# A change to a kernel

A Trainium2 kernel in raw Bass. Each change is traced through the code before it is run; then its result is given, and at the end why.

## The inputs

From the reference program:

~~~python
D_MODEL = 1024
BATCH = 1
SEQ = 512
DEPTH = 2
DEC_BATCH = 8
DEC_SEQ = 8
PAST_LEN = 2048
PAGE_SIZE = 128
N_A = DEPTH // 2
N_B = DEPTH - N_A
CONV_WIDTH = 31
D_FF = 4 * D_MODEL
PLE_DIM = 256
N_HEADS = 8
QK_NOPE = 128
QK_ROPE = 64
V_HEAD = 128
KV_LORA = 512
Q_LORA = 768
ROPE_THETA = 10000.0
Q_BLOCK = 128
EPS = 1e-6
SM_SCALE = (QK_NOPE + QK_ROPE) ** -0.5
kernel_name = 'yoco_conformer_mla_decoder_step'
_drawn_inputs = setup_inputs
def setup_inputs(seed: int = 0) -> dict:
    key = jax.random.key(seed)
    ks = iter(jax.random.split(key, 48))
    def nrm(shape, scale):
        return jax.random.normal(next(ks), shape, jnp.float32) * scale
    def gain(shape):
        return 1.0 + nrm(shape, 0.05)
    n_pages = PAST_LEN // PAGE_SIZE
    n_used = DEC_BATCH * n_pages
    n_phys = n_used + n_used // 4
    page_table = jax.random.permutation(next(ks), n_phys)[:n_used].reshape(DEC_BATCH, n_pages).astype(jnp.int32)
    return {
        'x_prompt': nrm((BATCH, SEQ, D_MODEL), 1.0),
        'x_sample': nrm((DEC_BATCH, DEC_SEQ, D_MODEL), 1.0),
        'state_conv': nrm((N_A, DEC_BATCH, CONV_WIDTH - 1, D_MODEL), 1.0),
        'cache_kv_latent': nrm((n_phys, PAGE_SIZE, KV_LORA), 1.0),
        'cache_k_rope': nrm((n_phys, PAGE_SIZE, QK_ROPE), 1.0),
        'page_table': page_table,
        'p_prompt': nrm((DEPTH, BATCH, SEQ, PLE_DIM), 1.0),
        'p_sample': nrm((DEPTH, DEC_BATCH, DEC_SEQ, PLE_DIM), 1.0),
        'norm_mix_pre': gain((DEPTH, D_MODEL)),
        'norm_mix_post': gain((DEPTH, D_MODEL)),
        'norm_ff_pre': gain((DEPTH, D_MODEL)),
        'norm_ff_post': gain((DEPTH, D_MODEL)),
        'conv_pw1': nrm((N_A, D_MODEL, 2 * D_MODEL), D_MODEL ** -0.5),
        'conv_dw': nrm((N_A, CONV_WIDTH, D_MODEL), CONV_WIDTH ** -0.5),
        'conv_dw_bias': nrm((N_A, D_MODEL), 0.01),
        'conv_ln_g': gain((N_A, D_MODEL)),
        'conv_ln_b': nrm((N_A, D_MODEL), 0.01),
        'conv_pw2': nrm((N_A, D_MODEL, D_MODEL), D_MODEL ** -0.5),
        'kv_in_norm': gain((D_MODEL,)),
        'w_dkv': nrm((D_MODEL, KV_LORA + QK_ROPE), D_MODEL ** -0.5),
        'kv_norm': gain((KV_LORA,)),
        'w_uk': nrm((KV_LORA, N_HEADS, QK_NOPE), KV_LORA ** -0.5),
        'w_uv': nrm((KV_LORA, N_HEADS, V_HEAD), KV_LORA ** -0.5),
        'w_dq': nrm((N_B, D_MODEL, Q_LORA), D_MODEL ** -0.5),
        'q_norm': gain((N_B, Q_LORA)),
        'w_uq': nrm((N_B, Q_LORA, N_HEADS * (QK_NOPE + QK_ROPE)), Q_LORA ** -0.5),
        'w_o': nrm((N_B, N_HEADS * V_HEAD, D_MODEL), (N_HEADS * V_HEAD) ** -0.5),
        'w_up': nrm((DEPTH, D_MODEL, D_FF), D_MODEL ** -0.5),
        'w_down': nrm((DEPTH, D_FF, D_MODEL), D_FF ** -0.5),
        'ple_proj': nrm((DEPTH, PLE_DIM, D_MODEL), PLE_DIM ** -0.5),
        'ple_gate': nrm((DEPTH, D_MODEL, D_MODEL), D_MODEL ** -0.5),
    }
def setup_inputs(seed=0):
    import zlib
    import numpy as np
    out = dict(_drawn_inputs(seed))
    spreads = {}
    factors = {'conv_dw_bias': 2.947, 'conv_ln_b': 6.042}
    for name, (base, spread) in spreads.items():
        noise = np.random.default_rng([zlib.crc32(name.encode()), seed]).standard_normal(out[name].shape)
        drawn = base * np.exp(spread * noise) if base else spread * noise
        out[name] = __import__('jax').numpy.asarray(drawn.astype(out[name].dtype))
    for name, factor in factors.items():
        out[name] = (out[name] * factor).astype(out[name].dtype)
    return out
~~~

## The kernel

This version passes the check below. Parts that the changes do not touch are left out, as marked.

~~~python
from contextlib import ExitStack
import numpy as np
import concourse.bass as bass
from concourse import mybir
F32 = mybir.dt.float32
F32R = mybir.dt.float32r
I32 = mybir.dt.int32
ACT = mybir.ActivationFunctionType
ALU = mybir.AluOpType
AX = mybir.AxisListType
P = 128
D = 1024
KT = D // P
TP, TS = 512, 64
T = TP + TS
H = T // 2
NS, TQ = 8, 8
# ... lines 18 to 29 left out
PLE = 256
NH, DN, DR, DV = 8, 128, 64, 128
CL, QL = 512, 768
# ... lines 33 to 36 left out
RING, WRING = 4, 4
SLOT = 4 * (CL + DR)
WSLOT, WPART = 2048, 1024
VP = TP + CW - 1
VSQ = TQ + CW - 1
VW = VP + NS * VSQ
class Order:
    def __init__(self, keys):
        self.at = {k: n + 1 for n, k in enumerate(keys)}
    def __call__(self, *key):
# ... lines 47 to 53 stand in the diff
PARTS, KIND = [], []
_d = _u = 0
for _n, _s, _k, _t, _parts in PHASES:
    RAW0[_n], DENSE0[_n], UNIT0[_n] = len(PARTS), _d, _u
# ... lines 58 to 80 left out
DENSE = [(g, k, j) for g, (k, j) in enumerate(KIND) if k not in ("cache", "uv")]
PART0, PART_AT = [], []
# ... lines 83 to 95 left out
TILES = {p: [(h, j, t) for g in groups for h in range(2) for j in g for t in range(slab_tiles(p, j))]
# ... lines 97 to 104 left out
        for n, (_, j, t) in enumerate(tiles):
# ... lines 106 to 118 left out
LANDED = [16 * sum(PARTS[g % RING:g + 1:RING]) for g in range(len(PARTS))]
# ... lines 120 to 137 left out
SQ = Order(SQ_KEYS)
# ... lines 139 to 141 left out
SUMS = [("x0", 0), ("x0", 1), ("lv", 0), ("y0", 0), ("lv", 1), ("y0", 1), ("x1", 0), ("m0", 0), ("x1", 1), ("m0", 1)] + LATER
ROOT = RSTD = Order(SUMS)
SCALED_BY_INPUT = ("m0", "m1", "ck", "cq")
ROW = Order([(s, h) for s, h in SUMS if s in SCALED_BY_INPUT])
SPLITS = [("x0", 0, KT), ("x0", 1, KT), ("sw", 0, KT), ("ff0", 0, KT), ("sw", 1, KT), ("ff0", 1, KT)] + \
    [(v, h, n) for v, n in (("g0", KT), ("kv", KT), ("mx", KT), ("cq", QL // P), ("o", NH), ("ff1", KT), ("g1", KT))
     for h in range(2)]
A = Order([(v, h, m) for v, h, n in SPLITS for m in range(n)])
# ... lines 150 to 163 left out
BANKS = 4
# ... lines 165 to 177 left out
def decoder_step(nc, io):
    with ExitStack() as ctx:
        def sb(name, shape, dt=F32):
            return ctx.enter_context(nc.sbuf_tensor(name, shape, dt))
        def sem(name):
            return ctx.enter_context(nc.semaphore(name))
        PS = ctx.enter_context(nc.psum_tensor("bank", [P, 8, 512], F32))
        bank = [PS[:, i, :] for i in range(8)]
        X = sb("X", [P, KT, T])
        AH, AL = sb("AH", [P, KT, T], F32R), sb("AL", [P, KT, T], F32R)
        with nc.sbuf_tensor("STAGE", [P, 3 * D], F32) as STAGE:
            pass
        with nc.sbuf_tensor("TURNED", [P, 18, 256], F32) as TURNED:
# ... lines 191 to 199 stand in the diff
            pass
        R2 = sb("R2", [P, 2, H])
# ... lines 202 to 204 left out
        ident, ones = sb("ident", [P, P]), sb("ones", [P, P])
# ... lines 206 to 209 left out
        with nc.sbuf_tensor("MORE", [P, 5 * PLE + 4 * WPART], F32R) as MORE:
            pass
        S = sb("S", [P, 8064])
# ... lines 213 to 226 left out
        KRZ = [S[:, 5184:5696], S[:, 2304:2816]]
        QLAT = S[:, 2880:4928].rearrange("p (s c q) -> p s c q", s=NS, c=4)
        CS = S[:, 4928:5184].rearrange("p (c t) -> p c t", c=4)
        QRS = [S[:, 5184:5696], R1[:, :, :].rearrange("p a b -> p (a b)")[:, 0:TP]]
        Q4 = [S[:, 1152 * e:1152 * e + 1152].rearrange("p (b q) -> p b q", b=18) for e in range(2)]
# ... lines 232 to 238 stand in the diff
        kv_stage = S[:, 4160:4736]
        kT = sq[:, :, :].rearrange("p a b -> p (a b)")[:, 0:TP]
        vn = root[:, :, :].rearrange("p a b -> p (a b)")[:, 0:TP]
# ... lines 242 to 248 left out
        landed = [sem(f"landed{i}") for i in range(RING)]
        hi_done, lo_done, pe_read_raw = sem("hi_done"), sem("lo_done"), sem("pe_read_raw")
        unit_done, bank_free = sem("unit_done"), sem("bank_free")
# ... lines 252 to 256 left out
        a_hi, a_lo, x_done, cq_scaled = sem("a_hi"), sem("a_lo"), sem("x_done"), sem("cq_scaled")
# ... lines 258 to 283 left out
        conv_step, v_done, gate_sig = sem("conv_step"), sem("v_done"), sem("gate_sig")
# ... lines 285 to 296 left out
        relu_done, u_hi, u_lo = sem("relu_done"), sem("u_hi"), sem("u_lo")
# ... lines 298 to 307 left out
        gain_of = {"x0": "mix_pre0", "ff0": "ff_pre0", "g0": None, "kv": "kv_in", "mx": "mix_pre1",
                   "cq": None, "ff1": "ff_pre1", "g1": None, "sw": None}
# ... lines 310 to 336 stand in the diff
        s_mm, s_masked, s_max, s_exp, s_rec, p_ready = (sem("s_mm"), sem("s_masked"), sem("s_max"), sem("s_exp"),
                                                        sem("s_rec"), sem("p_ready"))
# ... lines 339 to 345 stand in the diff
            sem("new_mm"), sem("csn_set"), sem("sm_step"), sem("exp_done"), sem("spt_mm"),
            sem("spt_c"), sem("out_mm"), sem("lat_out"))
        out_done = sem("out_done")
        dve_step, dup_set, zeroed = sem("dve_step"), sem("dup_set"), sem("zeroed")
        uv_natural, uv_turned = sem("uv_natural"), sem("uv_turned")
        qrs_mm, qrs_c, uv_mm, y_turned, y_copied_v, y_copied_a = (sem("qrs_mm"), sem("qrs_c"), sem("uv_mm"),
                                                                  sem("y_turned"), sem("y_copied_v"), sem("y_copied_a"))
# ... lines 353 to 362 stand in the diff
                sp.wait_ge(table_in, 16)
                sp.sem_clear(table_in)
            def page(n):
                return sp.value_load(table[0:1, n:n + 1], min_val=0, max_val=io["cache_kv_latent"].shape[0] - 1)
            def load_latents(u, s, pages):
                dst = half_pages(u, s).rearrange("p (a c) -> p a c", a=1)
                for q in range(4):
                    sp.dma_start(dst[32 * q:32 * q + 32],
                                 io["cache_kv_latent"].rearrange("n (p k) c -> p n (k c)", k=4)[:, bass.ds(pages[q], 1)])\
                        .then_inc(half_landed(u, s)[0], 16)
            def load_ropes(u, s, pages):
                dst = half_ropes(u, s).rearrange("p (a c) -> p a c", a=1)
                for q in range(4):
                    sp.dma_start(dst[32 * q:32 * q + 32],
                                 io["cache_k_rope"].rearrange("n (p k) c -> p n (k c)", k=4)[:, bass.ds(pages[q], 1)])\
                        .then_inc(half_landed(u, s)[0], 16)
# ... lines 379 to 407 stand in the diff
                    for k in (2 * e, 2 * e + 1):
                        pages = [page(8 * (k % 2) + q) for q in range(8)]
                        sp.wait_ge(unit_read, 4 * i + k - 3)
                        sp.wait_ge(ones_set, 1)
                        for s in range(2):
                            load_latents(k, s, pages[4 * s:4 * s + 4])
                            load_ropes(k, s, pages[4 * s:4 * s + 4])
        @block.sync
        def _(sp):
            def slot(g, a, b):
                return RAW[:, g % RING, a:b]
# ... lines 419 to 425 stand in the diff
                    return
                if kind == "kvh":
                    sp.wait_ge(pe_read_raw, j + 1)
                sp.wait_ge(lo_done, PART0[DENSE0[kind] + j + 1])
# ... lines 430 to 530 left out
            for j in range(4):
                g = RAW0["kvh"] + j
                free(g)
                for n, w in enumerate((io["w_uk"], io["w_uv"])):
                    sp.dma_start(slot(g, 1024 * n, 1024 * n + 1024).rearrange("p (k n) -> p k n", k=4),
                                 w.rearrange("(k p) h n -> p k (h n)", p=P)[:, :, 256 * j:256 * j + 256])\
                        .then_inc(landed[g % RING], 16)
            sp.wait_ge(rstd_done, RSTD("cq", 1))
# ... lines 539 to 545 stand in the diff
                sp.dma_start(slot(g, 0, WSLOT).rearrange("p (k n) -> p k n", k=4),
                             io["w_uv"].rearrange("(k p) h n -> p k (h n)", p=P)[:, :, 512 * j:512 * j + 512])\
                    .then_inc(landed[g % RING], 16)
            dense("wob", io["w_o"][0], KT, 256, 2)
            sp.wait_ge(a_lo, A("o", 1, NH - 1))
# ... lines 551 to 562 left out
        SN, PN = scratch[0:64, 0:64], scratch[0:64, 64:128]
        TOP, ALPHA, PSUMS = (scratch[:, 128 + 8 * k:136 + 8 * k] for k in range(3))
        STATE = scratch[:, 152:156]
        BOTH, FACTOR, MERGE = scratch[:, 156:160], scratch[:, 160:162], scratch[:, 162:166]
        SP = flat["prod"][:, 0:TP]
        SPT, NPT = flat["root"][:, 0:TP], flat["root"][:, TP:TP + 64]
        JOIN, SWAP, TWICE = flat["scaled"][:, 320:384], flat["scaled"][:, 384:512], flat["scaled"][:, 512:576]
        tflat = taps[:, :, :].rearrange("p m c -> p (m c)")
        KZ = tflat[:, 0:2 * TS].rearrange("p (r t) -> p r t", r=2)
# ... lines 572 to 586 stand in the diff
            return col(STATE, 2 * j)
        def total_of(j):
            return col(STATE, 2 * j + 1)
# ... lines 590 to 624 left out
        def used_at(d, q):
            _, kind, j = DENSE[d]
# ... lines 627 to 630 left out
        def _(act):
            def hi_part(w):
# ... lines 633 to 635 left out
                if w >= WRING:
# ... lines 637 to 643 stand in the diff
                    hi_part(w)
            part = [PART0[DENSE0["pw2"] + 2]]
            def hi_next(n=1):
                for w in range(part[0], min(part[0] + n, len(PART_AT))):
                    hi_part(w)
                part[0] += n
            def square(st, h, m, src):
                before = prev(SQ, (st, h, m), 2)
# ... lines 652 to 1107 left out
            def exp(hd, qb):
# ... lines 1109 to 1113 left out
                nc.scalar.activation(PB[n % 2][:, 0:w], bank[4 + n % 2][:, 0:w], ACT.Exp, scale=SCALE,
                                     bias=tiny[:, c + 1:c + 2], accum_out=tiny[:, c + 2:c + 3]).then_inc(s_exp, 1)
            def pt(hd, qb):
# ... lines 1117 to 1123 left out
                nc.scalar.activation(PT[:, 0:qb + 1, qb * P:(qb + 1) * P],
                                     bank[6][:, 0:(qb + 1) * P].rearrange("p (k q) -> p k q", q=P), ACT.Copy)\
                    .then_inc(pt_used, 1)
            def head_out(hd):
# ... lines 1128 to 1140 stand in the diff
                if hd:
                    pt(hd - 1, 3)
                    head_out(hd - 1)
# ... lines 1144 to 1162 left out
            def weights(u):
                i, j = divmod(u, 2)
                act.wait_ge(sm_step, SM("bias", j) + NSM * i)
                nc.scalar.activation(SP.rearrange("p (k a j) -> p a k j", k=4, a=4),
                                     all_scores(u).rearrange("p a (k j) -> p a k j", k=4), ACT.Exp, scale=SCALE,
                                     bias=nm(j), accum_out=col(PSUMS, j)).then_inc(exp_done, 1)
                if j == 0:
                    nc.scalar.activation(PN, SN, ACT.Exp, scale=SCALE, bias=nm(0)[0:64],
                                         accum_out=col(PSUMS, 4)[0:64]).then_inc(exp_done, 1)
                else:
                    nc.scalar.activation(col(ALPHA, j), nm(j - 1), ACT.Exp, scale=-1.0, bias=nm(j))\
                        .then_inc(exp_done, 1)
            def turned_weights(u):
# ... lines 1176 to 1204 stand in the diff
            act.wait_ge(uv_turned, 1)
            nc.scalar.activation(AH[:, :, TP:T], bank[5][:, 0:512].rearrange("p (h t) -> p h t", h=NH), ACT.Copy)\
                .then_inc(a_hi, NH)
# ... lines 1208 to 1230 left out
        def _(pool):
# ... lines 1232 to 1247 left out
            def lo_next(n=1):
                for w in range(part[0], min(part[0] + n, len(PART_AT))):
                    lo_part(w)
                part[0] += n
            def add(st, h, m):
                pool.wait_ge(sq_done, SQ(st, h, m))
                src, dst = sq[:, SQ(st, h, m) % 2, :], gathered(st, h)
                if m == 0:
                    before = [k for k in SUMS[:SUMS.index((st, h))] if k[1] == h]
                    if before and st not in ("m0", "m1"):
                        pool.wait_ge(rstd_done, RSTD(*before[-1]))
                    nc.gpsimd.tensor_copy(dst, src).then_inc(acc_done, 1)
                else:
                    pool.wait_ge(acc_done, ACC(st, h, m - 1))
                    nc.gpsimd.tensor_tensor(dst, dst, src, ALU.add).then_inc(acc_done, 1)
# ... lines 1263 to 1269 stand in the diff
            pool.wait_ge(lo_done, 2)
            lo(1)
# ... lines 1272 to 1437 left out
            pool.wait_ge(lo_done, part[0])
            pool.wait_ge(rope_step, 4)
            nc.gpsimd.tensor_copy(KRZ[0][0:DR], KR[0:DR, 0:TP]).then_inc(key_halves, 1)
            pool.wait_ge(kv_turned, 5)
# ... lines 1442 to 1447 stand in the diff
        @block.vector
        def _(dve):
# ... lines 1450 to 1950 left out
            def norm(hd, qb):
                n, c = 4 * hd + qb, 4 * (qb % 2)
                dve.wait_ge(s_exp, n + 1)
                nc.vector.reciprocal(tiny[:, c + 3:c + 4], tiny[:, c + 2:c + 3]).then_inc(s_rec, 1)
                dve.wait_ge(s_rec, n + 1)
                w = (qb + 1) * P
                nc.vector.tensor_scalar(PB[n % 2][:, 0:w], PB[n % 2][:, 0:w], tiny[:, c + 3:c + 4], None,
# ... lines 1958 to 1964 stand in the diff
                    dve.wait_ge(qrs_mm, r + 1)
                    nc.vector.tensor_copy(QRS[r].rearrange("p (s h t) -> p h s t", s=NS, h=NH),
                                          bank[r][:, 0:512].rearrange("p (h s t) -> p h s t", s=NS, h=NH))\
                        .then_inc(qrs_c, 1)
# ... lines 1969 to 1983 left out
            def turn_pages(u, s):
                dve.wait_ge(*half_landed(u, s))
                if u >= 2:
                    dve.wait_ge(score_mm, u - 1)
                nc.vector.transpose(TURN[u % 2][:, 0:16, 128 * s:128 * s + 128].rearrange("p b (k j) -> p k b j", k=4),
                                    half_pages(u, s).rearrange("p (k b j) -> p k b j", k=4, b=16)).then_inc(keys_turned, 1)
            def turn_ropes(u, s):
                dve.wait_ge(*half_landed(u, s))
                nc.vector.transpose(TURN[u % 2][:, 16:18, 128 * s:128 * s + 128].rearrange("p b (k j) -> p k b j", k=4),
                                    half_ropes(u, s).rearrange("p (k b j) -> p k b j", k=4, b=2)).then_inc(keys_turned, 1)
            def step(ins):
# ... lines 1995 to 2007 stand in the diff
                dve.wait_ge(score_mm, u + 1)
                step(nc.vector.tensor_reduce(col(TOP, j), all_scores(u), AX.XY, ALU.max))
                dve.wait_ge(sm_step, SM("top", j) + NSM * i)
                if j == 0:
                    step(nc.vector.tensor_scalar(nm(0), col(TOP, 0), col(TOP, 4), -SCALE, ALU.max, ALU.mult))
                else:
                    step(nc.vector.tensor_scalar(nm(j), col(TOP, j), -SCALE, nm(j - 1), ALU.mult, ALU.min))
            def unit_sum(u):
                i, j = divmod(u, 2)
                dve.wait_ge(exp_done, 2 * u + 2)
# ... lines 2018 to 2039 stand in the diff
                gain_output(2 * i + 1)
                dve.wait_ge(merge_exp, 1 + i)
                step(nc.vector.tensor_scalar(col(MERGE, 1), col(BOTH, 3), col(FACTOR, 1), None, ALU.mult))
                dve.wait_ge(merge_step, 3 + MERGES * i)
                step(nc.vector.tensor_scalar(col(MERGE, 2), col(BOTH, 1), col(FACTOR, 0), col(MERGE, 1),
                                             ALU.mult, ALU.add))
                dve.wait_ge(merge_step, 4 + MERGES * i)
                step(nc.vector.reciprocal(col(MERGE, 3), col(MERGE, 2)))
                dve.wait_ge(merge_step, 5 + MERGES * i)
                nc.vector.tensor_scalar(JOIN, TWICE, col(FACTOR, 0), col(MERGE, 3), ALU.mult, ALU.mult)\
                    .then_inc(out_done, 1)
# ... lines 2051 to 2080 left out
            norm(hd, 2)
            turn_pages(0, 1)
            turn_ropes(0, 1)
            top(hd, 3)
# ... lines 2085 to 2124 stand in the diff
            nc.vector.tensor_tensor(AL[:, :, TP:T], bank[5][:, 0:512].rearrange("p (h t) -> p h t", h=NH),
                                    AH[:, :, TP:T].bitcast(F32), ALU.subtract).then_inc(a_lo, NH)
            after_mixer("wo", "y1", "mix_post1", "ff1")
# ... lines 2128 to 2140 left out
        def _(pe):
# ... lines 2142 to 2585 left out
            def head_out(hd):
                pe.wait_ge(pt_used, 4 * hd + 4)
                pe.wait_ge(v_used, 2 * hd + 2)
# ... lines 2589 to 2595 stand in the diff
                pe.wait_ge(dup_set, 11)
                pe.wait_ge(v_used, 2 * NH)
                for r in range(2):
                    for h in range(NH):
# ... lines 2600 to 2651 stand in the diff
                        ins = nc.tensor.matmul(dst[g], SPT[:, k * P + 64 * g:k * P + 64 * g + 64],
# ... lines 2653 to 2666 stand in the diff
            pair_values(0, 0)
# ... lines 2668 to 2702 left out
            head_scores(hd, 3)
# ... lines 2704 to 2735 stand in the diff
                    pe.wait_ge(landed[g % RING], LANDED[g])
                for k in range(4):
                    for hd in (2 * p, 2 * p + 1):
                        a, rows64 = k * 512 + (hd % 4) * P, slice(64 * (hd % 2), 64 * (hd % 2) + 64)
# ... lines 2740 to 2789 left out
    hd = DR // 2
# ... lines 2791 to 2800 left out
def kernel(**inputs):
# ... lines 2802 to 2805 left out
    for name in _INS:
        a = np.ascontiguousarray(inputs[name])
        arrays[f"in_{name}"] = a
        io[name] = nc.dram_tensor(f"in_{name}", a.shape, mybir.dt.from_np(a.dtype), kind="ExternalInput").ap()
    arrays["in_consts"] = shape_constants()
    io["consts"] = nc.dram_tensor("in_consts", (P, 1600), F32, kind="ExternalInput").ap()
# ... lines 2812 to 2816 left out
~~~

## The check

Each version is built for the chip and then run in the instruction-level simulator with its race detector on. The run must end, and the outputs must be finite and agree with the reference within bounds. A version can fail by a data race, a semaphore race, a deadlock, NaN or inf, wrong values, a read of memory that it has not written, or a refusal by the build. The simulator fills memory that was never written with NaN and refuses most reads of bytes that still belong to an earlier tile.

## Change 1, to the kernel above

~~~diff
--- before.py
+++ after.py
@@ -47,7 +47,7 @@
         return self.at[key]
 PHASES = [("pw1", 8, KT, 2, 2), ("pw2", 4, KT, 2, 1), ("ffa", 4 * NCH, 0, 0, 1), ("pw2b", 4, KT, 2, 1),
           ("ple0", 1, 2, 8, 1), ("ffb", 4 * NCH, 0, 0, 1), ("gate0", 4, KT, 2, 1), ("dkv", 3, KT, 2, (1, 1, 2)), ("dq", 3, KT, 2, 1),
-          ("uq", 6, QL // P, 2, (2, 2, 2, 2, 4, 4)), ("kvh", 4, CL // P, 0, 2), ("cache", 16, 0, 0, 8), ("wo", 2, KT, 2, 1), ("uv", 2, CL // P, 0, 1),
+          ("uq", 6, QL // P, 2, (2, 2, 2, 2, 4, 4)), ("kvh", 4, CL // P, 0, 2), ("cache", 1, 0, 0, 0), ("wo", 2, KT, 2, 1), ("uv", 2, CL // P, 0, 1),
           ("wob", 2, KT, 2, 1),
           ("mlp1", 4 * NCH, 0, 0, 1), ("ple1", 1, 2, 8, 1), ("gate1", 4, KT, 2, 1)]
 RAW0, DENSE0, UNIT0, UNITS = {}, {}, {}, {}
@@ -191,9 +191,9 @@
             pass
         BH, BL = sb("BH", [P, FC, T], F32R), sb("BL", [P, FC, T], F32R)
         Y = sb("Y", [P, KT, T])
+        with nc.sbuf_tensor("HELD", [P, RING * SLOT + 2 * WRING * WPART], F32) as HELD:
+            pass
         RAW = sb("RAW", [P, RING, SLOT])
-        with nc.sbuf_tensor("WIDE", [P, 2, 8 * CL], F32) as WIDE:
-            pass
         WH, WL = sb("WH", [P, WRING, WPART], F32R), sb("WL", [P, WRING, WPART], F32R)
         R1 = sb("R1", [P, 2, H])
         with nc.sbuf_tensor("LATENTS", [P, 4 * TP], F32) as LATENTS:
@@ -232,7 +232,7 @@
         CK = S[:, 5696:8000].rearrange("p (c t) -> p c t", c=4)
         PT = S[:, 5696:7744].rearrange("p (k q) -> p k q", k=4)
         OUT, CSN = S[:, 5696:6208], S[:, 6208:6720]
-        ROPE_W = [S[:, 2304:2816], S[:, 6720:7232]]
+        QS = S[:, 7232:7616].rearrange("p (b q) -> p b q", b=6)
         TURN = [TURNED, yflat.rearrange("p (b k) -> p b k", b=18)]
         LATS = LATENTS[:, :].rearrange("p (c h s t) -> p c h s t", c=4, h=NH, s=NS)
         COS, SIN, ROT = S[:, 2880:3456], S[:, 3456:4032], S[:, 4032:4160]
@@ -310,27 +310,21 @@
         tokens = [(b * P, P) for b in range(4)] + [(TP, TS)]
         SLABS = {n: s for n, s, *_ in PHASES}
         KR_STEP = 7
-        SM = Order([("mask",), ("new_top",)] + [(w, j) for j in range(2) for w in ("top", "bias", "sum")])
+        SM = Order([("mask",), ("new_top",)] + [(w, j) for j in range(2) for w in ("top", "bias")] + [("sum", j) for j in range(2)])
         NSM = len(SM.at)
         UNITS2 = 2 * NS
         CHUNKS = 4
         OUTS = 3
         MERGES = 5
         Q4_LOADS = 18
-        def in_raw(u):
-            return u % 4 in (0, 3)
-        def raw_slab(u, s):
-            return 4 * (u // 4) + (0 if u % 4 == 0 else 2) + s
-        def raw_unit(slab):
-            return 4 * (slab // 4) + (0 if slab % 4 < 2 else 3)
+        UNIT_PAGES = 8 * CL
+        ROPES = [HELD[:, 4 * UNIT_PAGES:4 * UNIT_PAGES + 8 * DR], HELD[:, 4 * UNIT_PAGES + 8 * DR:4 * UNIT_PAGES + 16 * DR],
+                 S[:, 2304:2816], S[:, 6720:7232]]
         def half_pages(u, s):
-            if in_raw(u):
-                return RAW[:, (RAW0["cache"] + raw_slab(u, s)) % RING, 0:4 * CL]
-            return WIDE[:, u % 4 - 1, s * 4 * CL:(s + 1) * 4 * CL]
+            a = (u + 1) % 4 * UNIT_PAGES + s * 4 * CL
+            return HELD[:, a:a + 4 * CL]
         def half_ropes(u, s):
-            if in_raw(u):
-                return RAW[:, (RAW0["cache"] + raw_slab(u, s)) % RING, 4 * CL:SLOT]
-            return ROPE_W[u % 4 - 1][:, 256 * s:256 * s + 256]
+            return ROPES[u % 4][:, 256 * s:256 * s + 256]
         kvt_done, kvt_used, key_halves = sem("kvt_done"), sem("kvt_used"), sem("key_halves")
         v_mm, v_used, uk_mm, uk_used, ql_mm, ql_used = (sem("v_mm"), sem("v_used"), sem("uk_mm"), sem("uk_used"),
                                                         sem("ql_mm"), sem("ql_used"))
@@ -339,7 +333,8 @@
         pt_mm, pt_used, pv_mm = sem("pt_mm"), sem("pt_used"), sem("pv_mm")
         table_in, keys_turned, score_mm, unit_read, q4_in, csn_mm = (
             sem("table_in"), sem("keys_turned"), sem("score_mm"), sem("unit_read"), sem("q4_in"), sem("csn_mm"))
-        wide_in = [[sem(f"wide_in{k}{h}") for h in range(2)] for k in range(2)]
+        pages_in = [[sem(f"pages_in{k}{h}") for h in range(2)] for k in range(4)]
+        q4_set, qs_set, seen = sem("q4_set"), sem("qs_set"), sem("seen")
         swap_mm, swap_read, merge_step, merge_exp, fixed = (sem("swap_mm"), sem("swap_read"), sem("merge_step"),
                                                             sem("merge_exp"), sem("fixed"))
         new_mm, csn_set, sm_step, exp_done, spt_mm, spt_c, out_mm, lat_out = (
@@ -353,10 +348,7 @@
         table = sb("table", [1, PAGES], I32)
         block = ctx.enter_context(nc.Block())
         def half_landed(u, s):
-            if in_raw(u):
-                g = RAW0["cache"] + raw_slab(u, s)
-                return landed[g % RING], LANDED[g]
-            return wide_in[u % 4 - 1][s], 128 * (u // 4 + 1)
+            return pages_in[u % 4][s], 128 * (u // 4 + 1)
         def cache_loads(sp):
             def pages_of(sample):
                 sp.dma_start(table[:], io["page_table"][sample, :]).then_inc(table_in, 16)
@@ -379,29 +371,30 @@
             pages_of(slice(0, 1))
             sp.wait_ge(ones_set, 1)
             sp.wait_ge(lo_done, PART0[DENSE0["kvh"] + 4])
-            sp.wait_ge(pe_read_raw, 2)
+            sp.wait_ge(pe_read_raw, 3)
+            pages = [page(q) for q in range(16)]
             for s in range(2):
-                pages = [page(4 * s + q) for q in range(4)]
-                load_latents(0, s, pages)
-                load_ropes(0, s, pages)
+                load_latents(0, s, pages[4 * s:4 * s + 4])
             sp.wait_ge(kvt_done, NH)
             sp.wait_ge(v_mm, NH // 2)
             for s in range(2):
-                load_latents(1, s, [page(8 + 4 * s + q) for q in range(4)])
+                load_ropes(0, s, pages[4 * s:4 * s + 4])
+            for s in range(2):
+                load_latents(1, s, pages[8 + 4 * s:12 + 4 * s])
+                load_ropes(1, s, pages[8 + 4 * s:12 + 4 * s])
+            pages_of(slice(1, 2))
+            pages = [page(q) for q in range(16)]
+            for s in range(2):
+                load_latents(2, s, pages[4 * s:4 * s + 4])
+            sp.wait_ge(pe_read_raw, 4)
+            for s in range(2):
+                load_latents(3, s, pages[8 + 4 * s:12 + 4 * s])
             sp.wait_ge(s_mm, 4 * NH)
             for s in range(2):
-                load_ropes(1, s, [page(8 + 4 * s + q) for q in range(4)])
-            pages_of(slice(1, 2))
-            for s in range(2):
-                load_latents(2, s, [page(4 * s + q) for q in range(4)])
-            sp.wait_ge(pe_read_raw, 4)
+                load_ropes(2, s, pages[4 * s:4 * s + 4])
             sp.wait_ge(pv_mm, NH)
             for s in range(2):
-                load_ropes(2, s, [page(4 * s + q) for q in range(4)])
-            for s in range(2):
-                pages = [page(8 + 4 * s + q) for q in range(4)]
-                load_latents(3, s, pages)
-                load_ropes(3, s, pages)
+                load_ropes(3, s, pages[8 + 4 * s:12 + 4 * s])
             with sp.Fori(1, NS // 2) as i:
                 for e in range(2):
                     pages_of(bass.ds(2 * i + e, 1))
@@ -419,7 +412,7 @@
             def free(g, i=0):
                 kind, j = KIND[g - RING]
                 if kind == "cache":
-                    sp.wait_ge(unit_read, raw_unit(j) + 1)
+                    sp.wait_ge(unit_read, UNITS2)
                     return
                 if kind == "uv":
                     sp.wait_ge(uv_mm, 4 * j + 4)
@@ -539,7 +532,9 @@
             sp.dma_start(cmask, io["consts"][:, 128:256]).then_inc(consts, 16)
             sp.dma_start(nmask, io["consts"][0:64, 256:264]).then_inc(consts, 16)
             cache_loads(sp)
+            sp.wait_ge(unit_read, UNITS2 - 2)
             dense("wo", io["w_o"][0], KT, 256)
+            sp.wait_ge(unit_read, UNITS2)
             for j in range(2):
                 g = RAW0["uv"] + j
                 free(g)
@@ -572,15 +567,16 @@
         NMASK = tflat[0:64, 2 * TS:2 * TS + 120]
         DUP = [S[:, 7744:8000], flat["R2"][:, 160:416]]
         def score_bank(u, a):
-            return bank[a if u == 0 else 4 + a][:, 0:P]
-        def new_score_bank(i):
-            return bank[2 if i else 4][0:64, 256:320]
-        def swap_bank(i):
-            return bank[2 if i < NS - 1 else 6][:, 256:258]
-        def give_bank(i):
-            return bank[3 if i < NS - 1 else 7][:, 256:512]
+            return bank[4 - 4 * (u % 2) + a][:, 0:P]
         def all_scores(u):
-            return PS[:, 4:8, 0:P] if u else PS[:, 0:4, 0:P]
+            return PS[:, 4 - 4 * (u % 2):8 - 4 * (u % 2), 0:P]
+        def turn_bank(u):
+            return bank[4 - 4 * (u % 2)]
+        def value_bank(u):
+            return bank[5 - 4 * (u % 2)]
+        NEW_TURN, GIVEN, SWAPPED, NEW_SCORES = bank[7][0:64, 0:64], bank[6][:, 0:256], bank[2][:, 0:2], bank[3][0:64, 0:64]
+        def out_bank(hd):
+            return bank[7 if hd < NH - 1 else 1]
         def col(t, j):
             return t[:, j:j + 1]
         def nm(j):
@@ -637,7 +633,7 @@
                     s, v = room_user(w)
                     act.wait_ge(s, v)
                 if DENSE[d][1] == "wo":
-                    act.wait_ge(unit_read, UNITS2 - 2)
+                    act.wait_ge(unit_read, UNITS2 - 1)
                 nc.scalar.activation(split_part(WH, d, q), raw_part(d, q), ACT.Copy).then_inc(hi_done, 1)
             def hi(d):
                 for w in range(PART0[d], PART0[d + 1]):
@@ -1128,13 +1124,14 @@
                 act.wait_ge(pv_mm, hd + 1)
                 if hd == 0:
                     act.wait_ge(unit_done, unit_end("uq", 1))
-                nc.scalar.activation(AH[:, hd, 0:TP], bank[7][:, 0:TP], ACT.Copy).then_inc(a_hi, 1)
+                nc.scalar.activation(AH[:, hd, 0:TP], out_bank(hd)[:, 0:TP], ACT.Copy).then_inc(a_hi, 1)
             def queries(i):
+                dst = Q4[1 if i else 0]
                 for m in range(4):
                     for a in range(4):
-                        act.dma_start(Q4[i % 2][32 * a:32 * a + 32, 4 * m:4 * m + 4], QLAT[32 * m:32 * m + 32, i]).then_inc(q4_in, 16)
+                        act.dma_start(dst[32 * a:32 * a + 32, 4 * m:4 * m + 4], QLAT[32 * m:32 * m + 32, i]).then_inc(q4_in, 16)
                 for r in range(2):
-                    act.dma_start(Q4[i % 2][:, 16 + r], QRS[r][:, 64 * i:64 * i + 64]).then_inc(q4_in, 16)
+                    act.dma_start(dst[:, 16 + r], QRS[r][:, 64 * i:64 * i + 64]).then_inc(q4_in, 16)
             head_keys(0)
             for hd in range(NH):
                 exp(hd, 0)
@@ -1176,29 +1173,25 @@
                 act.wait_ge(spt_mm, u + 1)
                 if u:
                     act.wait_ge(unit_read, u)
-                nc.scalar.activation(SPT, bank[1][:, 0:TP], ACT.Copy).then_inc(spt_c, 1)
+                nc.scalar.activation(SPT, turn_bank(u)[:, 0:TP], ACT.Copy).then_inc(spt_c, 1)
                 if u % 2 == 0:
-                    nc.scalar.activation(NPT[0:64], bank[3][0:64, 0:64], ACT.Copy).then_inc(spt_c, 1)
-            def unit(u):
-                i, j = divmod(u, 2)
-                weights(u)
-                if u == 0:
-                    head_out(NH - 1)
-                    act.wait_ge(csn_mm, 1)
-                    nc.scalar.activation(CSN[0:64], bank[6][0:64, 0:CL], ACT.Copy).then_inc(csn_set, 1)
-                if j == 0 and u:
+                    nc.scalar.activation(NPT[0:64], NEW_TURN, ACT.Copy).then_inc(spt_c, 1)
+            head_out(NH - 1)
+            act.wait_ge(csn_mm, 1)
+            nc.scalar.activation(CSN[0:64], bank[2][0:64, 0:CL], ACT.Copy).then_inc(csn_set, 1)
+            act.wait_ge(s_mm, 4 * NH)
+            queries(1)
+            for i in range(NS):
+                if i:
                     weigh(i - 1)
-                turned_weights(u)
-                if j == 0 and i < NS - 1:
-                    act.wait_ge(s_mm, 4 * NH)
-                    if i:
-                        act.wait_ge(score_mm, 2 * i)
-                    queries(i + 1)
-            for u in range(UNITS2 - 1):
-                unit(u)
-            hi_next(2)
-            unit(UNITS2 - 1)
-            hi_next(2)
+                weights(2 * i)
+                turned_weights(2 * i)
+                weights(2 * i + 1)
+                turned_weights(2 * i + 1)
+                if i < NS - 2:
+                    act.wait_ge(q4_set, i + 2)
+                    queries(i + 2)
+            hi_next(4)
             weigh(NS - 1)
             act.wait_ge(uv_mm, NH)
             nc.scalar.activation(OUT, bank[4][:, 0:512], ACT.Copy).then_inc(uv_natural, 1)
@@ -1263,7 +1256,7 @@
             nc.gpsimd.memset(ones[:], 1.0 / D).then_inc(ones_set, 1)
             nc.gpsimd.memset(eps[:], EPS).then_inc(ones_set, 1)
             nc.gpsimd.memset(V[:, :, 0:CW - 1], 0.0).then_inc(ones_set, 1)
-            for s, n in ((bank_free, BANKS), (v_done, 3), (u_lo, 2)):
+            for s, n in ((bank_free, BANKS), (v_done, 3), (u_lo, 2), (out_done, OUTS), (lat_out, 2), (q4_set, 1)):
                 pool.sem_inc(s, n)
             for key in SQ_KEYS[:2 * KT]:
                 add(*key)
@@ -1442,6 +1435,21 @@
             pool.wait_ge(key_halves, 2)
             nc.gpsimd.memset(KRZ[1][0:DR], 0.0).then_inc(key_halves, 1)
             pool.wait_ge(key_halves, 3)
+            before = PART0[DENSE0["wo"]]
+            lo_next(before - part[0])
+            pool.wait_ge(pv_mm, NH)
+            pool.wait_ge(ql_used, NH)
+            pool.wait_ge(qrs_c, 2)
+            for i in range(1, NS):
+                if i > 1:
+                    pool.wait_ge(new_mm, i)
+                nc.gpsimd.tensor_copy(QS[:, 0:4, :], QLAT[:, i]).then_inc(qs_set, 1)
+                for r in range(2):
+                    nc.gpsimd.tensor_copy(QS[:, 4 + r, :], QRS[r][:, 64 * i:64 * i + 64]).then_inc(qs_set, 1)
+                pool.wait_ge(q4_in, 16 * Q4_LOADS * (i + 1))
+                pool.wait_ge(score_mm, 2 * i)
+                nc.gpsimd.tensor_copy(Q4[0], Q4[1]).then_inc(q4_set, 1)
+            pool.sem_inc(qs_set, 3)
             lo_next(rest - part[0])
             after_mixer("y1")
             mlp(1)
@@ -1958,7 +1966,7 @@
                                         ALU.mult).then_inc(p_ready, 1)
             def head_out(hd):
                 dve.wait_ge(a_hi, A("o", 0, hd))
-                nc.vector.tensor_tensor(AL[:, hd, 0:TP], bank[7][:, 0:TP], AH[:, hd, 0:TP].bitcast(F32), ALU.subtract)\
+                nc.vector.tensor_tensor(AL[:, hd, 0:TP], out_bank(hd)[:, 0:TP], AH[:, hd, 0:TP].bitcast(F32), ALU.subtract)\
                     .then_inc(a_lo, 1)
             def sample_ropes():
                 for r in range(2):
@@ -1995,13 +2003,13 @@
                 ins.then_inc(sm_step, 1)
             def new_top(i):
                 dve.wait_ge(new_mm, 1 + i)
-                step(nc.vector.tensor_tensor(SN, new_score_bank(i), NMASK[:, 56 - TQ * i:120 - TQ * i], ALU.add))
+                step(nc.vector.tensor_tensor(SN, NEW_SCORES, NMASK[:, 56 - TQ * i:120 - TQ * i], ALU.add))
                 dve.wait_ge(sm_step, SM("mask") + NSM * i)
                 step(nc.vector.tensor_reduce(col(TOP, 4)[0:64], SN, AX.X, ALU.max))
             def keep(i):
-                dve.wait_ge(out_mm, 1 + i)
+                dve.wait_ge(out_mm, 2 + i)
                 nc.vector.tensor_copy(LATS[:, :, :, i:i + 1, :],
-                                      give_bank(i).rearrange("p (c h s t) -> p c h s t", c=4, h=NH, s=1))\
+                                      GIVEN.rearrange("p (c h s t) -> p c h s t", c=4, h=NH, s=1))\
                     .then_inc(lat_out, 1)
             def unit_top(u):
                 i, j = divmod(u, 2)
@@ -2018,22 +2026,23 @@
                 if j == 0:
                     step(nc.vector.tensor_tensor(total_of(0), col(PSUMS, 0), col(PSUMS, 4), ALU.add))
                 else:
+                    dve.wait_ge(sm_step, SM("sum", 0) + NSM * i)
                     step(nc.vector.tensor_scalar(total_of(j), total_of(j - 1), col(ALPHA, j), col(PSUMS, j),
                                                  ALU.mult, ALU.add))
             def gain_output(u):
                 i, j = divmod(u, 2)
                 dve.wait_ge(unit_read, u + 1)
                 if j == 0:
-                    nc.vector.tensor_copy(OUT, bank[0][:, :]).then_inc(out_done, 1)
+                    nc.vector.tensor_copy(OUT, value_bank(u)[:, :]).then_inc(out_done, 1)
                 else:
-                    dve.wait_ge(out_done, j + OUTS * i)
-                    nc.vector.scalar_tensor_tensor(out=OUT, in0=OUT, scalar=col(ALPHA, j), in1=bank[0][:, :],
+                    dve.wait_ge(out_done, 1 + OUTS * (i + 1))
+                    nc.vector.scalar_tensor_tensor(out=OUT, in0=OUT, scalar=col(ALPHA, j), in1=value_bank(u)[:, :],
                                                    op0=ALU.mult, op1=ALU.add).then_inc(out_done, 1)
             def finish(i):
                 def step(ins):
                     ins.then_inc(merge_step, 1)
                 dve.wait_ge(swap_mm, 1 + i)
-                nc.vector.tensor_copy(BOTH[:, 2:4], swap_bank(i)).then_inc(swap_read, 1)
+                nc.vector.tensor_copy(BOTH[:, 2:4], SWAPPED).then_inc(swap_read, 1)
                 step(nc.vector.tensor_copy(BOTH[:, 0:2], STATE[:, 2:4]))
                 dve.wait_ge(swap_read, 1 + i)
                 step(nc.vector.tensor_tensor(col(MERGE, 0), nm(1), col(BOTH, 2), ALU.min))
@@ -2085,40 +2094,42 @@
             nc.vector.memset(col(TOP, 4), NEG).then_inc(zeroed, 1)
             nc.vector.memset(col(PSUMS, 4), 0.0).then_inc(zeroed, 1)
             dve.wait_ge(zeroed, 4)
+            norm(hd, 3)
             new_top(0)
-            norm(hd, 3)
             turn_pages(1, 0)
-            unit_top(0)
             head_out(hd)
             nc.vector.memset(CSN[64:P], 0.0).then_inc(zeroed, 1)
             nc.vector.memset(NPT[64:P], 0.0).then_inc(zeroed, 1)
-            turn_pages(1, 1)
-            unit_sum(0)
-            turn_ropes(1, 0)
-            turn_ropes(1, 1)
             for r in range(2):
                 nc.vector.tensor_copy(SWAP[:, 64 * r:64 * r + 64], ident[:, 64 - 64 * r:128 - 64 * r]).then_inc(fixed, 1)
             nc.vector.tensor_tensor(TWICE, ident[:, 0:64], ident[:, 64:128], ALU.add).then_inc(fixed, 1)
             dve.wait_ge(fixed, 3)
-            for u in range(1, UNITS2):
-                i, j = divmod(u, 2)
-                if u < UNITS2 - 1:
-                    turn_pages(u + 1, 0)
-                    turn_pages(u + 1, 1)
+            turn_pages(1, 1)
+            turn_ropes(1, 0)
+            turn_ropes(1, 1)
+            for i in range(NS):
+                u, more = 2 * i, i < NS - 1
                 unit_top(u)
-                if u < UNITS2 - 1:
-                    turn_ropes(u + 1, 0)
-                    turn_ropes(u + 1, 1)
+                if more:
+                    turn_pages(u + 2, 0)
+                    turn_pages(u + 2, 1)
+                unit_top(u + 1)
+                if more:
+                    turn_ropes(u + 2, 0)
+                    turn_ropes(u + 2, 1)
+                    turn_pages(u + 3, 0)
                 unit_sum(u)
-                if j and i:
+                unit_sum(u + 1)
+                if i:
                     keep(i - 1)
-                if j:
-                    gain_output(u - 1)
-                else:
-                    finish(i - 1)
-                if j and i < NS - 1:
+                gain_output(u)
+                if more:
+                    turn_pages(u + 3, 1)
+                    turn_ropes(u + 3, 0)
+                    turn_ropes(u + 3, 1)
+                finish(i)
+                if more:
                     new_top(i + 1)
-            finish(NS - 1)
             keep(NS - 1)
             evacuate("wo", lambda h, m: half(Y, m, h), PAIRS, 0, 3)
             dve.wait_ge(a_hi, A("o", 1, NH - 1))
@@ -2589,7 +2600,7 @@
                 if hd:
                     pe.wait_ge(a_lo, A("o", 0, hd - 1))
                 for k in range(4):
-                    ins = nc.tensor.matmul(bank[7][:, k * P:TP], vn[:, k * P:(k + 1) * P], PT[:, k, k * P:TP],
+                    ins = nc.tensor.matmul(out_bank(hd)[:, k * P:TP], vn[:, k * P:(k + 1) * P], PT[:, k, k * P:TP],
                                            start=k == 0, stop=k == 3)
                 ins.then_inc(pv_mm, 1)
             def sample_ropes():
@@ -2600,52 +2611,31 @@
                         ins = nc.tensor.matmul(bank[r][:, h * TS:(h + 1) * TS], DUP[h % 2][:, P * r:P * r + P],
                                                QR[:, h // 2, TP:T], start=True, stop=True)
                     ins.then_inc(qrs_mm, 1)
-            def new_keys(i):
-                pe.wait_ge(q4_in, 16 * Q4_LOADS * (i + 1))
-                if i > 1:
-                    pe.wait_ge(swap_read, i - 1)
-                dst = new_score_bank(i)
+            def new_keys(q):
                 for c in range(4):
-                    nc.tensor.matmul(dst, QLAT[:, i, c, :], CS[:, c, :], start=c == 0, stop=False)
+                    nc.tensor.matmul(NEW_SCORES, q[c], CS[:, c, :], start=c == 0, stop=False)
                 for r in range(2):
-                    ins = nc.tensor.matmul(dst, Q4[i % 2][:, 16 + r, :], KZ[:, r, :], start=False, stop=r == 1)
+                    ins = nc.tensor.matmul(NEW_SCORES, q[4 + r], KZ[:, r, :], start=False, stop=r == 1)
                 ins.then_inc(new_mm, 1)
-            def scores(u):
-                pe.wait_ge(keys_turned, CHUNKS * (u + 1))
+            def scores(j):
                 for n in range(18):
                     b = 4 * (n % 4) + n // 4 if n < 16 else n
                     for a in range(4):
                         rows32 = slice(32 * a, 32 * a + 32)
                         for g in range(2):
-                            ins = nc.tensor.matmul(score_bank(u, a)[64 * g:64 * g + 64], Q4[u // 2 % 2][rows32, n, :],
-                                                   TURN[u % 2][rows32, b, P * g:P * g + P], start=n == 0, stop=n == 17)
+                            ins = nc.tensor.matmul(score_bank(j, a)[64 * g:64 * g + 64], Q4[0][rows32, n, :],
+                                                   TURN[j][rows32, b, P * g:P * g + P], start=n == 0, stop=n == 17)
                 ins.then_inc(score_mm, 1)
-            def turn(u):
-                i, j = divmod(u, 2)
-                pe.wait_ge(exp_done, 2 * u + (1 if j else 2))
-                if j == 0 and i > 1:
-                    pe.wait_ge(lat_out, i - 1)
+            def turn(j):
                 for k in range(4):
-                    ins = nc.tensor.transpose(bank[1][:, k * P:(k + 1) * P], SP[:, k * P:(k + 1) * P], ident[:, :])
+                    ins = nc.tensor.transpose(turn_bank(j)[:, k * P:(k + 1) * P], SP[:, k * P:(k + 1) * P], ident[:, :])
                 if j == 0:
-                    ins = nc.tensor.transpose(bank[3][0:64, 0:64], PN, ident[0:64, 0:64])
+                    ins = nc.tensor.transpose(NEW_TURN, PN, ident[0:64, 0:64])
                 ins.then_inc(spt_mm, 1)
-            def swap(i):
-                pe.wait_ge(sm_step, NSM + NSM * i)
-                if i < NS - 1:
-                    pe.wait_ge(sm_step, SM("mask") + NSM * (i + 1))
-                pe.wait_ge(fixed, 3)
-                nc.tensor.matmul(swap_bank(i), SWAP, STATE[:, 2:4], start=True, stop=True).then_inc(swap_mm, 1)
             def values(u):
-                i, j = divmod(u, 2)
-                pe.wait_ge(spt_c, 3 * i + (3 if j else 2))
-                dst = [bank[0][64 * g:64 * g + 64, 0:512] for g in range(2)]
-                if j:
-                    swap(i)
-                    pe.wait_ge(out_done, j + OUTS * i)
-                else:
-                    pe.wait_ge(csn_set, 1)
-                    pe.wait_ge(zeroed, 6)
+                j = u % 2
+                dst = [value_bank(j)[64 * g:64 * g + 64, 0:512] for g in range(2)]
+                if j == 0:
                     nc.tensor.matmul(dst[0], NPT, CSN, start=True, stop=False)
                 for k in range(4):
                     for g in range(2):
@@ -2653,14 +2643,43 @@
                                                half_pages(u, g)[:, k * CL:(k + 1) * CL],
                                                start=k == 0 and (j > 0 or g == 1), stop=k == 3)
                 ins.then_inc(unit_read, 1)
-            def give(i):
-                pe.wait_ge(out_done, OUTS + OUTS * i)
-                if i < NS - 1:
-                    pe.wait_ge(spt_c, 3 * (i + 1) + 2)
+            def values_of(e, j):
+                with pe.If(e):
+                    values(2 + j)
+                with pe.Else():
+                    values(j)
+            def give():
                 for c in range(4):
-                    ins = nc.tensor.matmul(give_bank(i)[:, c * 64:(c + 1) * 64], OUT[:, c * P:(c + 1) * P], JOIN,
-                                           start=True, stop=True)
+                    ins = nc.tensor.matmul(GIVEN[:, c * 64:(c + 1) * 64], OUT[:, c * P:(c + 1) * P], JOIN, start=True,
+                                           stop=True)
                 ins.then_inc(out_mm, 1)
+            def sequence(i, e):
+                pe.wait_ge(q4_set, i + 1)
+                pe.wait_ge(out_done, OUTS * i + 1)
+                pe.wait_ge(lat_out, i + 1)
+                pe.wait_ge(keys_turned, 2 * CHUNKS * i + CHUNKS)
+                scores(0)
+                pe.wait_ge(a_lo, A("o", 0, NH - 1))
+                pe.wait_ge(csn_set, 1)
+                pe.wait_ge(out_done, OUTS * i + OUTS)
+                pe.wait_ge(sm_step, NSM * i + SM("mask"))
+                pe.wait_ge(keys_turned, 2 * CHUNKS * i + 2 * CHUNKS)
+                scores(1)
+                pe.wait_ge(exp_done, 4 * i + 2)
+                turn(0)
+                give()
+                pe.wait_ge(zeroed, 6)
+                pe.wait_ge(spt_c, 3 * i + 2)
+                values_of(e, 0)
+                pe.wait_ge(exp_done, 4 * i + 3)
+                turn(1)
+                pe.wait_ge(sm_step, NSM * i + NSM)
+                nc.tensor.matmul(SWAPPED, SWAP, STATE[:, 2:4], start=True, stop=True).then_inc(swap_mm, 1)
+                pe.wait_ge(qs_set, 3 * i + 3)
+                new_keys([QS[:, c, :] for c in range(6)])
+                pe.wait_ge(spt_c, 3 * i + 3)
+                pe.sem_inc(seen, 1)
+                values_of(e, 1)
             rot(1, QR[:, 0, :])
             head_keys(0)
             rot(2, QR[:, 1, :])
@@ -2704,32 +2723,24 @@
             head_turn(hd, 2)
             pe.wait_ge(ql_used, NH)
             pe.wait_ge(qrs_c, 2)
-            new_keys(0)
-            scores(0)
+            pe.wait_ge(q4_in, 16 * Q4_LOADS)
+            new_keys([QLAT[:, 0, c, :] for c in range(4)] + [Q4[0][:, 16 + r, :] for r in range(2)])
+            for c in range(4):
+                ins = nc.tensor.transpose(bank[2][0:TS, c * P:(c + 1) * P], CS[:, c, :], ident[:, :])
+            ins.then_inc(csn_mm, 1)
             head_turn(hd, 3)
             head_out(hd)
-            pe.wait_ge(pt_used, 4 * NH)
-            for c in range(4):
-                ins = nc.tensor.transpose(bank[6][0:TS, c * P:(c + 1) * P], CS[:, c, :], ident[:, :])
-            ins.then_inc(csn_mm, 1)
-            turn(0)
-            for u in range(1, UNITS2):
-                i, j = divmod(u, 2)
-                if u == 1:
-                    pe.wait_ge(csn_set, 1)
-                    pe.wait_ge(a_lo, A("o", 0, NH - 1))
-                scores(u)
-                if j and i:
-                    give(i - 1)
-                values(u - 1)
-                turn(u)
-                if j and i < NS - 1:
-                    new_keys(i + 1)
-            values(UNITS2 - 1)
+            pe.wait_ge(fixed, 3)
+            with pe.Fori(0, NS // 2) as o:
+                with pe.Fori(0, 2) as e:
+                    sequence(2 * o + e, e)
+            pe.wait_ge(swap_read, NS)
             product("wo", None, 0, 1)
-            give(NS - 1)
+            pe.wait_ge(out_done, OUTS * (NS + 1))
+            pe.wait_ge(lat_out, NS + 1)
+            give()
             product("wo", None, 1, 2)
-            pe.wait_ge(lat_out, NS)
+            pe.wait_ge(lat_out, NS + 2)
             for p in range(NH // 2):
                 g = RAW0["uv"] + p // 2
                 if p % 2 == 0:
~~~

### Trace

1. Hunks in order.
- PHASES: "cache" shrinks to one slab of 0 parts; the ring indices of "wo" onward shift.
- `WIDE` goes. `HELD` (F32, opened and closed before `RAW`) aliases `RAW`, `WH` and `WL`.
- `ROPE_W` goes; `QS = S[:, 7232:7616]` is new.
- `SM` order becomes mask, new_top, top0, bias0, top1, bias1, sum0, sum1.
- `half_pages` and `half_ropes` move into `HELD` and `ROPES`; new semaphores `pages_in`, `q4_set`, `qs_set`, `seen`.
- `cache_loads` is reordered; "wo" and "uv" loads wait on `unit_read`.
- Banks: scores and turn/value banks alternate by parity; `NEW_TURN` 7, `GIVEN` 6, `SWAPPED` 2, `NEW_SCORES` 3; the last head's output goes to bank 1.
- ACT: queries for i > 0 land in `Q4[1]`; new per-sequence loop.
- Pool: pre-increments `out_done` 3, `lat_out` 2, `q4_set` 1; copies `QS` and `Q4[0]`.
- DVE: new loop and new wait values.
- PE: `sequence` inside two nested `Fori` loops, with `If`/`Else`.

2. `HELD` layout. Its width is 4·2304 + 2·4·1024 = 17408 elements.
- Page slots of 4096 cover 0 to 16384, and `ROPES[0:2]` cover 16384 to 17408, so the layout fits.
- `RAW` is 0 to 9216, `WH` 9216 to 13312, `WL` 13312 to 17408.
- Unit 0 sits at 4096 to 8192 (RAW slots 1 to 3), unit 1 at 8192 to 12288, unit 2 at 12288 to 16384, unit 3 at 0 to 4096 (slots 0 and 1).

3. Do early loads overwrite live "kvh" slabs? RAW0["kvh"] = 17 + 13 + 8·NCH = 30 + 8·NCH, which is 2 mod 4. Slabs 0 to 3 use slots 2, 3, 0, 1.
- Unit 0 waits `pe_read_raw >= 3`, which frees slots 2, 3 and 0.
- Unit 0 also covers 4096 to 4608, the last 512 elements of slot 1 (2304 to 4608). Slab 3 fills only `slot(g, 0, 2048)`, that is 2304 to 4352.
- So 4096 to 4352 is the k = 3 block of `w_uv` for slab 3, written before `pe_read_raw` reaches 4.
- The wait `lo_done >= PART0[DENSE0["kvh"] + 4]` covers the split of that part. Whether PE reads the `w_uv` half raw lies in lines left out, so this stays open.
- Unit 3 waits `pe_read_raw, 4`, which frees its slots.

4. `WH` and `WL` are overwritten by units 1 and 2 and by ropes 0 and 1, all after `kvt_done, NH` and `v_mm, NH // 2`, where the old `WIDE` load also waited. On reuse, `hi_part` for "wo" waits `unit_read >= 15`. Unit 15 lies in slot (15+1)%4 = 0, elements 0 to 4096, outside `WH`.
- "wo" raw slabs: RAW0["cache"] is 2 mod 4, so "wo" takes slots 3 and 0. Slot 3 (6912 to 9216) overlaps units 12 and 13, covered by `unit_read >= 14`.
- Slot 0 holds unit 15's pages until `unit_read = 16`. The call `dense("wo", io["w_o"][0], KT, 256)` may load both slabs.
- For the second slab, g − RING is "kvh" slab 2, so `free` waits only on `pe_read_raw` and `lo_done`, both long met.
- The later call `dense("wob", ..., 256, 2)` suggests an offset argument, with each phase loading its own 2 slabs. On that reading slab 1 enters slot 0 after only `unit_read >= 14`, while `values` for unit 15 still reads 0 to 2304. The body of `dense` is left out.

5. Rechecking the index sum: 8 + 4 + 4N + 4 + 1 + 4N + 4 + 3 + 3 + 6 = 33 + 8N. Step 3 miscounted; RAW0["kvh"] is 1 mod 4.
- Slabs 0 to 3 use slots 1, 2, 3, 0. `pe_read_raw >= 3` frees slots 1 to 3, exactly unit 0's range, which closes step 3. Unit 3's wait for 4 frees slot 0.
- "cache" is 1 mod 4, so "wo" takes slots 2 and 3 (4608 to 9216), under units 12 and 13. `unit_read >= 14` covers both, which closes step 4.
- "uv" takes slots 0 and 1, after `unit_read >= 16`.

6. Counts in the PE loop.
- `out_done` starts at 3, and sequence i adds 3 (gain, gain, JOIN). Scores(0) overwrites banks 4 to 7 and waits `3i+1`, the read of bank 5 by `gain_output(2i−2)`, for i = 1 the value 4.
- Scores(1) waits `3i+3`, all of sequence i−1, which frees banks 0 to 2 and `JOIN`.
- `give` in trip i delivers sequence i−1, so `out_mm` = i+1, and `keep(i−1)` waits 2+(i−1), which matches.
- `lat_out` starts at 2; keep(k) brings it to 3+k. Trip i overwrites bank 6, filled by trip i−1's give of sequence i−2. That needs i+1, which is the printed wait.
- Pool adds to `out_done` at start, before any dependent work.

7. Trip 0 calls `give()` with no sequence finished. It reads `OUT = S[:, 5696:6208]` and `JOIN = flat["scaled"][:, 320:384]`.
- `OUT` holds `PT` bytes, written under `S`. With PT row k = 0 covering all 512 columns, it is initialised.
- PT's writers are ordered by `pt_used` and `a_lo`, which PE waits on.
- `JOIN` is first written in `finish(0)`, which comes after this give. Earlier contents of "scaled" come from lines left out. The result of this give is never kept.
- `finish(0)` writes JOIN after `swap_mm >= 1`, a later matmul, and the Trainium skill page "TensorE: Matmul & The Clock Gate" has matmuls completing in program order.

8. Does `gain_output(2i)` overwrite `OUT` while give reads it? It waits `unit_read >= 2i+1`, raised by `values_of(e, 0)`, issued after give. Turn(0) and give write banks 4, 7 and 6 after `exp_done >= 4i+2`, so ACT has finished reading the scores.

9. ScalarE `SP`: `weights(2i+1)` follows `turned_weights(2i)`, which waited on `spt_mm`, so turn(0) has read `SP`. `SN` is rewritten by `new_top(i+1)` after DVE waited on `exp_done`. `weigh(i−1)` now precedes `weights(2i)`; its body is left out.

10. `NEW_SCORES` in bank 3 is written after `exp_done >= 4i+3`, so unit 2i+1's scores are consumed. The next scores(1) waits `SM("mask")` for trip i+1. `SWAPPED` in bank 2 is read in `finish(i)`, before JOIN's increment.
- In the last trip `new_keys` reads a stale `QS` and its result is unused; `pool.sem_inc(qs_set, 3)` meets the wait for 24.

11. Semaphores with two sources. `q4_set` is 1, then i+1 after copy i. ACT waits i+2 before `queries(i+2)` overwrites `Q4[1]`, which matches.
- The trailing `pool.sem_inc(qs_set, 3)` is a sequencer increment. Could it meet an earlier wait? The wait for 21 needs the copies of i = 7. The Trainium skill page "PSUM — Partial Sum Buffer" says such an increment does not wait for earlier engine instructions to complete.
- Pool issues it after its waits on `q4_in` and `score_mm >= 14`, with no wait on `qs_set`. PE's wait for 21 comes in trip 6, after `score_mm` reaches 14.
- So +3 can land while that wait is pending, and nothing orders it after the three copies of i = 7. Mixed increments can meet the wait for 21.
- At i = 1, `QS` overlaps `PT` and is written after `pv_mm, NH`.

12. Weighing. The slot arithmetic, bank hand-overs and counts close. The remaining printed defect is the bare `qs_set` increment, unordered against the wait for 21 and the copies beneath it. The trip-0 read of `JOIN` and register use in the nested loops depend on lines left out. A semaphore race on `qs_set` is forecast as the first flagged fault, with a pass the next most likely outcome.

Verdict before the run: it fails with a semaphore race (chance of passing: 42 in 100).

### Result

The version failed with a semaphore race.

~~~text
SemaphoreRace: PE (I-19008) waits for semaphore $214 qs_set >= 21, which can be met by Pool (I-6121) (incremented it to 19), Pool (I-6122) (incremented it to 20), Pool (I-6123) (incremented it to 21) and also by Pool (I-6127) (incremented it to 24): on hardware the wait may pass after either.
~~~

## Trying a fix

Step 11 found this fault: I-6121 to I-6123 are the three `QS` copies of i = 7, which bring `qs_set` to 21, and I-6127 is the bare `pool.sem_inc(qs_set, 3)`. The repair must order it after those copies; a Pool wait for 21 does that.

~~~diff
--- before.py
+++ after.py
@@ -1450,4 +1450,5 @@
                 pool.wait_ge(score_mm, 2 * i)
                 nc.gpsimd.tensor_copy(Q4[0], Q4[1]).then_inc(q4_set, 1)
+            pool.wait_ge(qs_set, 3 * (NS - 1))
             pool.sem_inc(qs_set, 3)
             lo_next(rest - part[0])
~~~

The added wait needs 3 · 7 = 21, all from copies Pool has already issued, so it cannot deadlock. The last increment then follows everything that PE's wait for 21 counts, and the total stays 24 for the last trip. The printed counts of `q4_set`, `out_done` and `lat_out` close as well. A second fault may still hide in the trip-0 read of `JOIN` or in the left-out slab and loop code, so a pass is likely but not certain. Chance of passing: 80 in 100.

The patched version passed the check.

The pass confirms that the race is gone and that no second fault was hidden behind it in the check; the patched version was not run on a chip. The patch cures the fault, since the wait counts completions of the copies themselves. It gives up only that Pool could go on to `lo_next(rest - part[0])` before the last copies had completed. No other printed top-up needs it: the others stand at Pool's start, before the loop.

## Why change 1 failed

For a wait for at least a count, an uncounted increment is safe when it is ordered after the wait, or after the increments that the wait counted. The bare `pool.sem_inc(qs_set, 3)` was ordered after neither.

Harm on a chip is not settled. By the Trainium skill page "PSUM — Partial Sum Buffer", a sequencer increment can fire before earlier engine instructions complete, so it could stand in for unfinished copies and `new_keys` would read a partly written `QS`. But Pool issues those copies once `new_mm` is 7, and its waits for `q4_in` and for `score_mm` to reach 14 stand between them and the top-up, a margin that nothing guarantees. `qs_set` is new; the earlier kernel has no such lines.

The trace in hindsight. Step 11 decided it, naming the bare increment and the wait for 21; the message confirms both.

False: step 3, "30 + 8·NCH, which is 2 mod 4": the sum is 33 + 8·NCH, 1 mod 4. Step 4, "wo" takes "slots 3 and 0": it takes slots 2 and 3. The "kvh" slots 2, 3, 0, 1 of step 3 and step 4's "cache" at 2 mod 4 are the same slip: they are slots 1, 2, 3, 0 and 1 mod 4, so slot 1 holds slab 0 and not slab 3. Step 5 corrected the indices.

Steps 3, 4, 7 and 9 rested on left-out lines (raw `w_uv` reads, `dense`, earlier contents of "scaled", `weigh`). The patched version keeps trip 0's `give()` reading `JOIN` and the nested `Fori` loops, so both doubts of step 12 close for the check.

To carry over. When a bare `sem_inc` tops up a semaphore to satisfy a loop's last wait, check that the top-up is ordered after the completion increments that the wait before it counts, or after that wait itself, for instance by a wait of the issuing engine; otherwise the top-up can meet the earlier wait in their place.
